# A change to a kernel

A Trainium2 kernel in raw Bass. Each change is traced through the code before it is run; then its result is given, and at the end why.

## The inputs

From the reference program:

~~~python
D_MODEL = 2048
BATCH = 1
SEQ = 256
DEPTH = 1
DEC_BATCH = 8
DEC_SEQ = 8
PAST_LEN = 1024
PAGE_SIZE = 128
HEAD_DIM = 64
A_HEADS = 16
A_PATTERNS = ((128, 1), (512, 4), (2048, 16))
A_WIN = max(w for w, _ in A_PATTERNS)
B_HEADS = 16
B_KV_HEADS = 2
B_GROUP = B_HEADS // B_KV_HEADS
B_WIN = 128
A_WIDTH = A_HEADS * HEAD_DIM
B_WIDTH = B_HEADS * HEAD_DIM
B_KV_WIDTH = B_KV_HEADS * HEAD_DIM
MIX_WIDTH = A_WIDTH + B_WIDTH
IN_WIDTH = 3 * A_WIDTH + B_WIDTH + 2 * B_KV_WIDTH
ATTN_SCALE = HEAD_DIM ** -0.5
N_BUCKETS = 32
MAX_EXACT = N_BUCKETS // 2
MAX_DISTANCE = A_WIN
MEM_LEN = 256
MEM_HEADS = 4
MEM_HEAD_DIM = 128
MEM_WIDTH = MEM_HEADS * MEM_HEAD_DIM
PEER_HEADS = 8
PEER_NKEYS = 128
PEER_EXPERTS = PEER_NKEYS * PEER_NKEYS
PEER_DKEY = 256
PEER_TOPK = 16
TOKEN_BLOCK = 128
BLK = 128
EPS = 1e-6
kernel_name = "hybrid_dilated_swa_peer_decoder_step"
~~~

The reference program's inputs, by name, type and shape:

~~~text
x_prompt: float32 [1, 256, 2048]
x_sample: float32 [8, 8, 2048]
cache_a_k: float32 [1, 8, 1024, 16, 64]
cache_a_v: float32 [1, 8, 1024, 16, 64]
cache_b_k: float32 [1, 8, 128, 2, 64]
cache_b_v: float32 [1, 8, 128, 2, 64]
cache_mem_k: float32 [1, 8, 256, 4, 128]
cache_mem_v: float32 [1, 8, 256, 4, 128]
mem_prompt: float32 [1, 256, 2048]
ln_mix: float32 [1, 2048]
w_in: float32 [1, 2048, 4352]
ln_a_out: float32 [1, 1024]
ln_b_out: float32 [1, 1024]
w_out: float32 [1, 2048, 2048]
b_sinks: float32 [1, 16]
rel_bias: float32 [32, 32]
ln_cross: float32 [1, 2048]
ln_mem: float32 [1, 2048]
w_cq: float32 [1, 2048, 512]
w_ckv: float32 [1, 2048, 1024]
w_co: float32 [1, 512, 2048]
ln_ffn: float32 [1, 2048]
w_pq: float32 [1, 2048, 2048]
sub_keys_1: float32 [1, 128, 128]
sub_keys_2: float32 [1, 128, 128]
expert_u: float32 [1, 16384, 2048]
expert_v: float32 [1, 16384, 2048]
ln_final: float32 [2048]
~~~

## The kernel

This version passes the check below. Parts that the changes do not touch are left out, as marked.

~~~python
import math
from contextlib import ExitStack
import numpy as np
import concourse.bass as bass
from concourse import mybir
F32 = mybir.dt.float32
U32 = mybir.dt.uint32
ALU = mybir.AluOpType
ACT = mybir.ActivationFunctionType
AX_X = mybir.AxisListType.X
P = 128
D = 2048
KT = D // P
NP_TOK, NS_TOK = 256, 64
NT = NP_TOK + NS_TOK
REQ, QPR = 8, 8
# ... lines 17 to 19 left out
MEM, MEM_HEADS, MEM_DH = 256, 4, 128
# ... lines 21 to 23 left out
T_QA, T_KA, T_QB, T_KB, T_VA, T_VB, T_IN = 0, 8, 16, 24, 25, 33, 34
# ... lines 25 to 31 left out
WR_N = 4
# ... lines 33 to 35 left out
URING, VRING = 3, 4
FEW = 16
REST = NT - P
DENSE = REST - FEW
NCH = NKEY
# ... lines 41 to 50 left out
FIRST_TILE, THE_REST = 0, 1
# ... lines 52 to 72 left out
OUT_WITH = {0: ((0, 1), (2, 3, 4)), 1: ((5, 6), (7, 8, 9)), 2: ((10, 11), (12, 13, 14)), 3: ((15,), ())}
# ... lines 74 to 87 left out
def build(nc, d):
    with ExitStack() as ctx:
        def sem(name):
            return ctx.enter_context(nc.semaphore(name))
# ... lines 92 to 96 left out
        HT = region("HT", KT * NT)
        BIG = region("BIG", NCH * DENSE + (URING + 2) * D)
        OT = BIG[:, 0:KT * NT]
        QK = BIG[:, 5120:16000]
# ... lines 101 to 107 left out
        ident, ones = const(P), const(P)
# ... lines 109 to 116 left out
        stat = const(80)
# ... lines 118 to 128 left out
        def norm_room(at, n):
            sq_g = BIG[:, at:at + 4 * n].rearrange("p (r t) -> p r t", r=4)
            acc_g = BIG[:, at + 4 * n:at + 6 * n].rearrange("p (r t) -> p r t", r=2)
            return sq_g, acc_g, BIG[:, at + 6 * n:at + 8 * n], BIG[:, at + 8 * n:at + 10 * n]
        sq2, acc2, rms2, rs2 = zip(norm_room(16832, P), norm_room(18112, REST))
        sq_own = [BIG[:, 32256 + k * P:32384 + k * P] if k < 4 else HT[:, 1392 + k * P:1520 + k * P] for k in range(KT)]
# ... lines 135 to 146 left out
        head_mask = HT[:, 1136:1392]
        qpad_a = [HT[:, 1392 + i * 256:1648 + i * 256] for i in range(2)]
        qpad_b = [HT[:, 3824 + i * 128:3952 + i * 128] for i in range(2)]
        kbT = HT[:, 4080:5104].rearrange("p (n u) -> p n u", n=REQ)
        vb = VB[:, :].rearrange("p (n w) -> p n w", n=REQ)
# ... lines 152 to 157 left out
        o_masked = VTF[:, 2176:2432]
        o_pair = VTF[:, 2688:2816]
        km_p, vm_p = BIG[:, 7680:8704], BIG[:, 8704:9728]
        qc = [HT[:, 1904:2416].rearrange("p (h t) -> p h t", h=4), BIG[:, 5120:5888].rearrange("p (h t) -> p h t", h=4)]
# ... lines 162 to 168 stand in the diff
        C = BIG[:, 0:NCH * DENSE]
        C_by = C.rearrange("p (c t) -> p c t", t=DENSE)
        h_few = BIG[:, NCH * DENSE:NCH * DENSE + D]
        u_ring = [BIG[:, NCH * DENSE + (1 + r) * D:NCH * DENSE + (2 + r) * D] for r in range(URING)]
        h_tok = BIG[:, NCH * DENSE + (URING + 1) * D:NCH * DENSE + (URING + 2) * D]
        v_ring = u_ring + [h_tok]
        qp = BIG[:, 0:KT * P].rearrange("p (f t) -> p f t", f=KT)
        qs = BIG[:, KT * P:KT * REST].rearrange("p (v z a t) -> p v z a t", v=PH // 2, z=2, a=2)
        sc = [BIG[:, 14784:16832], BIG[:, 16832:18880], BIG[:, 18880:19904]]
        tk = BIG[:, 20032:22336]
# ... lines 179 to 210 left out
        bank = [half[:, i * 512:(i + 1) * 512] for half in (low, big) for i in range(4)]
        GROUP, CROSS, FFN = 0, 1, 2
# ... lines 213 to 246 left out
        s_sS, s_smax, s_sexp, s_srd = sem("s_scores"), sem("s_max"), sem("s_exp"), sem("s_recip")
        s_sT, s_sTev, s_sO, s_sOev = sem("s_turned"), sem("s_turned_kept"), sem("s_out"), sem("s_pair")
        s_sP, s_sPev = sem("s_pair_turned"), sem("s_kept")
        s_memp = sem("mem_prompt_in")
# ... lines 251 to 253 left out
            return [sem(name + "_first"), sem(name + "_rest")]
        s_gsq, s_gadd, s_gss = both("group_squares"), both("group_squares_added"), both("group_square_sums")
        s_grms, s_grs, s_gh = both("group_rms"), both("group_inv_rms"), both("group_normed")
        s_xadd, s_qev, s_pev = both("stream_added"), both("cross_queries"), both("peer_queries")
# ... lines 258 to 263 stand in the diff
        s_dv, s_gx, s_gxe, s_idx = sem("dve_chain"), sem("gate_diff"), sem("gate_exp"), sem("experts_chosen")
        s_gates = sem("gates_ready")
        s_ug = [sem(f"u_in{r}") for r in range(URING)]
        s_vg = [sem(f"v_in{r}") for r in range(VRING)]
# ... lines 268 to 285 left out
        def chunk_wait(eng, c):
            eng.wait_ge(s_w[c % WR_N], 16 * (c // WR_N + 1))
        def stream_wait(eng, pos):
            eng.wait_ge(s_w[slot_at(pos)], arrivals(pos))
# ... lines 290 to 296 stand in the diff
            return bank[5 + v % 2 if v < V_REQ[0] else 7][:, 0:256]
        def values_out(v):
            return bank[5 + v % 2 if v < V_REQ[0] else 2 + v % 2][:, 0:P]
        def probsT_of(v):
            return probsT_c[0 if v < V_REQ[0] else 1][:, v % 2, :]
        @block.sync
        def _(sp):
            def mem_part(i):
                part = slice(i * 4 * MEM, (i + 1) * 4 * MEM)
# ... lines 306 to 320 left out
            with sp.Fori(0, 8) as i:
                for r in range(WR_N):
                    sp.wait_ge(s_used, i * WR_N + (C_IN + r - WR_N + 1))
                    sp.dma_start(WR[:, r * D:(r + 1) * D], d["wall"][bass.ds(i * WR_N + (C_IN + r), 1)].rearrange("o p w -> (o p) w")).then_inc(s_w[r], 16)
                    for name in ("ka", "va"):
                        src = d[name + "_flat"][bass.ds(i * WR_N + r, 1)].rearrange("o p w -> (o p) w")
                        dst = d[name + "_out"][bass.ds(i * WR_N + r, 1)].rearrange("o p w -> (o p) w")
                        sp.dma_start(dst, src).then_inc(s_copy, 16)
# ... lines 329 to 341 left out
            def mem_keys(g):
                sp.dma_start(km.rearrange("p (n w) -> p n w", n=4), d["kmT"][4 * g:4 * g + 4].rearrange("n p w -> p n w")).then_inc(s_km[g], 16)
            def mem_values(g):
                for n in range(4):
                    sp.dma_start(vm[n], d["vm"][4 * g + n]).then_inc(s_vm[g], 16)
            for chunk in STREAM:
# ... lines 348 to 350 left out
                    sp.wait_ge(s_used, FREED["out", 1, 15])
                    mem_keys(0)
                    mem_values(0)
                if before == POS["pq", 0, 10]:
# ... lines 355 to 361 stand in the diff
                else:
                    sp.wait_ge(s_used, FREED[STREAM[before - C_OUT]])
                slot = slot_at(pos)
                sp.dma_start(WR[:, slot * D:(slot + 1) * D], d["wall"][IN_WALL[stage] + f]).then_inc(s_w[slot], 16)
# ... lines 366 to 381 left out
        def _(pool):
# ... lines 383 to 390 left out
            pool.dma_start(kbT, d["kbT"].rearrange("p (n u) -> p n u", n=REQ)).then_inc(s_kb, 16)
            pool.dma_start(head_mask, d["head_mask"]).then_inc(s_mask, 16)
# ... lines 393 to 397 left out
            pool.dma_start(km_p, d["mk_out"]).then_inc(s_memp, 16)
            pool.dma_start(vm_p, d["mv_out"]).then_inc(s_memp, 16)
# ... lines 400 to 424 left out
        def _(act):
# ... lines 426 to 470 left out
            for n in range(2):
                act.wait_ge(s_used, W_IN)
                act.wait_ge(s_memrs, 2)
                nc.scalar.activation(mem_v[:, n * 512:(n + 1) * 512], bank[4 + n], ACT.Copy, scale=mem_rs_col[:, 2 * n:2 * n + 1]).then_inc(s_memev, 1)
# ... lines 475 to 477 left out
            for n in range(9):
# ... lines 479 to 483 left out
                nc.scalar.activation(VT[0:m, t, q * 512:q * 512 + w], bank[3 + n % 2][0:m, 0:w], ACT.Copy).then_inc(s_vtev, 1)
            def exp_p(p):
                pb, b = probs_p[:, p % 2], 16 * (p % 2)
                act.wait_ge(s_max, p + 1)
                for s in range(2):
                    for q, (lo, hi) in enumerate(((0, 256), (256, 384))):
                        c = b + 2 * s + q
                        ins = nc.scalar.activation(pb[:, s, lo:hi], pb[:, s, lo:hi], ACT.Exp, bias=stat[:, c:c + 1], scale=1.0, accum_out=stat[:, c + 4:c + 5])
                if p >= 8:
                    for s in range(2):
                        c, h = b + 2 * s, p % 8 + 8 * s
                        ins = nc.scalar.activation(stat[:, c + 8:c + 10], stat[:, c:c + 2], ACT.Exp, bias=sink_prompt[:, h:h + 1], scale=1.0)
                ins.then_inc(s_exp, 1)
            def turned_p(p):
                for s in range(2):
# ... lines 499 to 501 left out
                    nc.scalar.activation(probsT_p[:, s, :], bank[s][:, 0:384], ACT.Copy).then_inc(s_Tev, 1)
# ... lines 503 to 512 left out
            root(FIRST_TILE, GROUP)
            def exp_c(v):
                act.wait_ge(s_cmax, v + 1)
                if v >= 2:
                    act.wait_ge(s_cT, v - 1)
                nb = v % 2
# ... lines 519 to 526 stand in the diff
                act.wait_ge(s_smax, 2 * n + 1)
                nc.scalar.activation(s_a, s_a, ACT.Exp, bias=stat[:, b:b + 1], scale=1.0, accum_out=stat[:, b + 2:b + 3]).then_inc(s_sexp, 1)
                act.wait_ge(s_smax, 2 * n + 2)
                nc.scalar.activation(s_b, s_b, ACT.Exp, bias=stat[:, b + 1:b + 2], scale=1.0, accum_out=stat[:, b + 3:b + 4])
                nc.scalar.activation(stat[:, b + 4:b + 5], stat[:, b + 1:b + 2], ACT.Exp, bias=sink_sample, scale=1.0).then_inc(s_sexp, 1)
                act.wait_ge(s_sT, 3 * n + 1)
                nc.scalar.activation(pT_a[0:NEWK, 0:P], bank[2][0:NEWK, 0:P], ACT.Copy)
                nc.scalar.activation(pT_a[:, P:384], bank[2][:, P:384], ACT.Copy).then_inc(s_sTev, 1)
                act.wait_ge(s_sT, 3 * n + 2)
                nc.scalar.activation(pT_a[:, 384:896], bank[3][:, 0:512], ACT.Copy).then_inc(s_sTev, 1)
                act.wait_ge(s_sT, 3 * n + 3)
                nc.scalar.activation(pT_b[:, 0:P], bank[7][:, 256:384], ACT.Copy)
                nc.scalar.activation(pT_b[0:NEWK, P:2 * P], bank[7][0:NEWK, 384:512], ACT.Copy).then_inc(s_sTev, 1)
                for f in (*OUT_WITH[n][0], *OUT_WITH[n][1]) if n in OUT_WITH else ():
                    square(FIRST_TILE, CROSS, f)
                if n == 3:
                    root(FIRST_TILE, CROSS)
# ... lines 544 to 549 left out
            for k in range(4):
                square(FIRST_TILE, FFN, k)
            act.wait_ge(s_sPev, 4 * REQ)
            for k in range(12):
                square(FIRST_TILE, FFN, 4 + k)
                square(THE_REST, GROUP, k)
            root(FIRST_TILE, FFN)
# ... lines 557 to 559 left out
            def keep_query(g, f):
                act.wait_ge(s_used, DONE["pq", g, f])
                src = tile_out("pq", g, f)
                if g == FIRST_TILE:
                    nc.scalar.activation(qp_first[f], src, ACT.Copy).then_inc(s_pev[0], 1)
                else:
                    nc.scalar.activation(qp[:, f, :], src[:, 0:P], ACT.Copy)
                    nc.scalar.activation(qs[:, f // 2 % (PH // 2), f % 2, f // PH, :], src[:, P:REST], ACT.Copy).then_inc(s_pev[1], 1)
            def keep_scores(c):
                t, h, n = GROUPS[c]
                act.wait_ge(s_sc, c + 1)
                nc.scalar.activation(sc[t][:, h * 256:(h + n) * 256], key_bank(c)[:, 0:256 * n], ACT.Copy).then_inc(s_scev, 1)
            def keep_rows(i, to, src):
                act.wait_ge(s_xt, i)
                nc.scalar.activation(to, src, ACT.Copy).then_inc(s_ht, 1)
# ... lines 575 to 579 left out
            square(THE_REST, CROSS, 0)
            keep_rows(2, x_tok, rows_of(big))
            square(THE_REST, CROSS, 1)
            keep_scores(1)
            for k in range(2, 9):
                square(THE_REST, CROSS, k)
            for f in range(4, 8):
                keep_query(FIRST_TILE, f)
            for k in range(9, KT):
                square(THE_REST, CROSS, k)
                if k == 9:
                    keep_scores(2)
            keep_query(FIRST_TILE, 8)
            root(THE_REST, CROSS)
            keep_query(FIRST_TILE, 9)
            for it in range(7):
                if it < 6:
# ... lines 597 to 602 stand in the diff
            for k in range(KT):
                square(THE_REST, FFN, k)
            keep_query(FIRST_TILE, 14)
            root(THE_REST, FFN)
            keep_query(FIRST_TILE, 15)
            keep_scores(4)
            for f in range(KT):
                keep_query(THE_REST, f)
# ... lines 611 to 628 left out
            def weigh_hots(g):
                act.wait_ge(s_hot, g + 1)
                for j in range(4):
                    x = hot[0][g % 2][:, j]
                    nc.scalar.activation(x, x, ACT.Copy, scale=turned[2][:, 4 * g + j:4 * g + j + 1]).then_inc(s_weighed, 1)
            weigh_hots(0)
            weigh_hots(1)
            for c in range(MAP_LO, NCH):
                for g in maps_of(c):
# ... lines 638 to 640 left out
                    src = bank[4 + g % 4].rearrange("p (t c) -> p c t", t=4)[:, c:NCH, :]
                    nc.scalar.activation(C_by[:, c:NCH, 4 * g:4 * g + 4], src, ACT.Copy).then_inc(s_gcp, 1)
# ... lines 643 to 655 left out
            nc.scalar.activation(rows_of(junk), x_tok, ACT.Square, accum_out=stat[:, 40:41]).then_inc(s_ysq, 1)
            act.wait_ge(s_ysq, 1)
            nc.scalar.activation(stat[:, 43:44], stat[:, 40:41], ACT.Sqrt, bias=eps, scale=1.0 / D).then_inc(s_yrms, 1)
# ... lines 659 to 666 left out
        def _(dve):
# ... lines 668 to 680 left out
            def norm(which, x, gain, out, width):
# ... lines 682 to 687 left out
                for k in range(KT):
                    nc.vector.scalar_tensor_tensor(out=out[:, k * width:(k + 1) * width], in0=x[:, k * width:(k + 1) * width],
                                                   scalar=gain[:, k:k + 1], in1=rs[:, 0:width], op0=ALU.mult, op1=ALU.mult).then_inc(s_h, 1)
# ... lines 691 to 706 left out
            def group_norm(g, u, k):
# ... lines 708 to 710 left out
                nc.vector.scalar_tensor_tensor(out=out, in0=x[:, k * NT:(k + 1) * NT][:, COLS[g]],
                                               scalar=gain[:, k:k + 1], in1=rs2[g][:, at:at + WIDTH[g]], op0=ALU.mult, op1=ALU.mult).then_inc(s_gh[g], 1)
# ... lines 713 to 718 left out
            for k in range(KT):
                if k % 4 == 0:
                    dve.wait_ge(s_memx[k // 4], 16)
                nc.vector.tensor_scalar(mem_h[:, k * MEM:(k + 1) * MEM], mem_x[:, k * MEM:(k + 1) * MEM], G_MEM[:, k:k + 1], None, ALU.mult).then_inc(s_h, 1)
# ... lines 723 to 725 left out
            nc.vector.reciprocal(mem_rs, rms[:, 0:MEM]).then_inc(s_rs, 1)
# ... lines 727 to 729 left out
            for n in range(4):
                dve.wait_ge(s_used, n + 1)
                nc.vector.tensor_tensor(mem_kT[:, n * MEM:(n + 1) * MEM], bank[n % 2][:, 0:MEM], mem_rs, ALU.mult).then_inc(s_memev, 1)
            norm("mix", XT, G_MIX, HT, NT)
            dve.wait_ge(s_used, W_IN)
            with dve.Fori(0, 8) as i:
                for r in range(4):
                    dve.wait_ge(s_used, i * 4 + (W_IN + r + 1))
                    nc.vector.tensor_scalar(QK[:, bass.ds(i * (4 * NT) + r * NT, NT)], bank[r % 2][:, 0:NT], 1.0, None, ALU.mult).then_inc(s_ev, 1)
            for f in (T_IN - 2, T_IN - 1):
                dve.wait_ge(s_used, W_IN + f + 1)
                nc.vector.tensor_scalar(QK[:, f * NT:(f + 1) * NT], bank[f % 2][:, 0:NT], 1.0, None, ALU.mult).then_inc(s_ev, 1)
# ... lines 742 to 764 left out
            def step_p(p):
# ... lines 766 to 791 left out
                if last:
                    dve.wait_ge(s_dv, mr)
                    nc.vector.tensor_scalar(pl[:, 0, 0:256], pl[:, 0, 0:256], rd[:, 0:1], None, ALU.mult)
                    nc.vector.tensor_scalar(pl[:, 0, 256:384], pl[:, 0, 256:384], rd[:, 1:2], None, ALU.mult).then_inc(s_nrm, 1)
                if now:
                    dve.wait_ge(s_dv, m4)
                    mx = stat[:, b:b + 4]
                    if p >= 8:
                        sink = minus_sink[:, p % 8:p % 8 + 9:8].unsqueeze(2).broadcast_to([P, 2, 2])
                        nc.vector.scalar_tensor_tensor(out=by_block(mx), in0=by_block(t_max), scalar=-1.0, in1=sink, op0=ALU.mult, op1=ALU.min).then_inc(s_max, 1)
                    else:
                        nc.vector.tensor_scalar(mx, t_max, -1.0, None, ALU.mult).then_inc(s_max, 1)
                if last:
                    nc.vector.tensor_scalar(pl[:, 1, 0:256], pl[:, 1, 0:256], rd[:, 2:3], None, ALU.mult)
                    nc.vector.tensor_scalar(pl[:, 1, 256:384], pl[:, 1, 256:384], rd[:, 3:4], None, ALU.mult).then_inc(s_nrm, 1)
# ... lines 807 to 815 left out
            def pads(n):
# ... lines 817 to 823 left out
                for s in range(2):
                    rows = slice(64 * s, 64 * s + 64)
                    pa = qpad_a[n % 2][rows, :].rearrange("p (j c) -> p j c", c=32)[:, :, QPR * s:QPR * s + QPR]
                    nc.vector.tensor_copy(pa, src_a[rows, :, t0:t0 + QPR]).then_inc(s_qpad, 1)
                    pb = qpad_b[n % 2][rows, 64 * s:64 * s + 64].rearrange("p (j q) -> p j q", q=QPR)
                    nc.vector.tensor_copy(pb, src_b[rows, :, t0:t0 + QPR]).then_inc(s_qpad, 1)
            def softmax_s(n):
# ... lines 831 to 839 left out
                nc.vector.tensor_scalar(stat[:, b:b + 1], stat[:, 52:53], -1.0, None, ALU.mult).then_inc(s_smax, 1)
# ... lines 841 to 845 left out
                nc.vector.tensor_scalar(stat[:, b + 1:b + 2], stat[:, 53:54], sink_sample, -1.0, ALU.max, ALU.mult).then_inc(s_smax, 1)
            def pair_s(n):
                b = 16 + 8 * (n % 2)
                dve.wait_ge(s_sexp, 2 * n + 2)
                link(nc.vector.tensor_tensor(stat[:, b + 3:b + 4], stat[:, b + 3:b + 4], stat[:, b + 4:b + 5], ALU.add))
                link(nc.vector.reciprocal(stat[:, b + 5:b + 7], stat[:, b + 2:b + 4]))
                dve.wait_ge(s_vrused, 6 * n + 6)
                link(nc.vector.scalar_tensor_tensor(out=o_masked, in0=bank[4][:, 0:256], scalar=stat[:, b + 5:b + 6], in1=head_mask, op0=ALU.mult, op1=ALU.mult))
                if n:
                    dve.wait_ge(s_sP, n)
                nc.vector.tensor_reduce(o_pair[:, 0:64], o_masked.rearrange("p (h e) -> p e h", h=4), AX_X, ALU.add)
                dve.wait_ge(s_sO, n + 1)
                for s in range(2):
                    rows = slice(64 * s, 64 * s + 64)
                    ins = nc.vector.tensor_scalar(o_pair[rows, 64:128], bank[7][rows, 64 * s:64 * s + 64], stat[rows, b + 6:b + 7], None, ALU.mult)
                ins.then_inc(s_sOev, 1)
            def keep_s(n):
                dve.wait_ge(s_sP, n + 1)
                t0 = NP_TOK + QPR * n
                for m in range(2):
                    for s in range(2):
                        dst = OT[64 * s:64 * s + 64, m * 8 * NT:(m + 1) * 8 * NT].rearrange("p (j t) -> p j t", t=NT)[:, :, t0:t0 + QPR]
                        if m == 0:
                            src = bank[7][0:64, 128:256].rearrange("p (j a q) -> p j a q", a=2, q=QPR)[:, :, s, :]
                        else:
                            src = bank[7][64:128, 128 + 64 * s:192 + 64 * s].rearrange("p (j q) -> p j q", q=QPR)
                        nc.vector.tensor_copy(dst, src).then_inc(s_sPev, 1)
# ... lines 873 to 878 left out
            def keep_cross_query(g, f):
                dve.wait_ge(s_used, DONE["cq", g, f])
                nc.vector.tensor_copy(qc[g][:, f, :], tile_out("cq", g, f)).then_inc(s_qev[g], 1)
            def pads_c(r):
# ... lines 883 to 889 stand in the diff
                nb = v % 2
                dve.wait_ge(s_cS, v + 1)
                if v:
                    dve.wait_ge(s_cmax, v)
                link(nc.vector.tensor_reduce(stat[:, 56:57], score_out(v), AX_X, ALU.max))
                nc.vector.tensor_scalar(stat[:, 64 + nb:65 + nb], stat[:, 56:57], -MEM_SCALE, None, ALU.mult).then_inc(s_cmax, 1)
            def norm_c(v):
                nb = v % 2
                dve.wait_ge(s_cexp, v + 1)
# ... lines 899 to 915 stand in the diff
                group_norm(FIRST_TILE, GROUP, k)
            for n in range(REQ):
                with_scores, with_turn = OUT_WITH[n] if n in OUT_WITH else ((), ())
                if n + 2 < REQ:
# ... lines 920 to 922 left out
                else:
                    for f in with_scores:
                        add_to_stream(FIRST_TILE, CROSS, f)
                if n + 1 < REQ:
                    softmax_s(n + 1)
                if n:
                    for f in with_scores:
                        add_to_stream(FIRST_TILE, CROSS, f)
                for f in with_turn:
                    add_to_stream(FIRST_TILE, CROSS, f)
                for f in (*with_scores, *with_turn)[:-1] if n < 3 else ():
                    group_square(FIRST_TILE, CROSS, f)
                if n == 3:
                    group_square(FIRST_TILE, CROSS, 15)
                    group_inverse(FIRST_TILE, CROSS)
                    for k in range(KT):
                        group_norm(FIRST_TILE, CROSS, k)
# ... lines 940 to 942 left out
                if n in (6, 7):
                    out_c(2 * (n - 6))
                    out_c(2 * (n - 6) + 1)
# ... lines 946 to 1022 left out
            def weigh(t):
                n = HEADS_OF[t]
                dve.wait_ge(s_gxe, EXP_OF[t])
                link(nc.vector.tensor_reduce(stat[:, 60:60 + n], gexp[t], AX_X, ALU.add))
                link(nc.vector.reciprocal(stat[:, 68:68 + n], stat[:, 60:60 + n]))
                nc.vector.tensor_tensor(gate[t].rearrange("p (h k) -> p h k", h=n), gexp[t], stat[:, 68:68 + n].unsqueeze(2).broadcast_to([P, n, PK]), ALU.mult).then_inc(s_gates, 1)
            def u_dot(n):
                dve.wait_ge(s_ug[n % URING], 16 * (n // URING + 1))
                u = u_ring[n % URING]
                nc.vector.scalar_tensor_tensor(out=u, in0=u, scalar=1.0, in1=h_tok if n < SLOTS else h_few, op0=ALU.mult, op1=ALU.mult, accum_out=dots[:, n:n + 1]).then_inc(s_udot, 1)
            def v_row(n):
# ... lines 1034 to 1037 left out
                if n == 0:
                    nc.vector.tensor_scalar(h_few, row, weight, None, ALU.mult).then_inc(s_vsum, 1)
                elif n < FEW:
                    nc.vector.scalar_tensor_tensor(out=h_few, in0=row, scalar=weight, in1=h_few, op0=ALU.mult, op1=ALU.add).then_inc(s_vsum, 1)
                else:
                    nc.vector.scalar_tensor_tensor(out=x_tok, in0=rows_of(row), scalar=weight, in1=x_tok, op0=ALU.mult, op1=ALU.add).then_inc(s_vsum, 1)
# ... lines 1044 to 1048 left out
                u_dot(row[0])
                row[0] += 1
            for part in range(3):
                choose_part(0, part)
            for k in range(KT):
# ... lines 1054 to 1060 stand in the diff
                    choose_part(1, k - 1)
                if 10 <= k <= 12:
                    choose_part(2, k - 10)
                if k != 9:
                    next_row()
# ... lines 1066 to 1068 left out
            group_inverse(THE_REST, CROSS)
            for k in range(KT):
                group_norm(THE_REST, CROSS, k)
            for f in range(4):
                keep_cross_query(THE_REST, f)
                next_row()
            dve.wait_ge(s_qev[1], 4)
            pads_c(0)
            for it in range(9):
                v = 4 + it
                if 1 <= it <= 6:
                    norm_c(v - 1)
                if it < 6:
# ... lines 1082 to 1092 stand in the diff
                    group_square(THE_REST, FFN, k - 1)
                if k in (5, 10):
                    next_row()
            group_square(THE_REST, FFN, KT - 1)
            group_inverse(THE_REST, FFN)
            for k in range(KT):
                group_norm(THE_REST, FFN, k)
# ... lines 1100 to 1106 left out
            while row[0] < ROWS_BEFORE:
                n = row[0]
                if n % 3 == 0 and later:
                    choose_part(*later.pop(0))
                    if not later:
                        first = slice(0, FEW)
                        link(nc.vector.scalar_tensor_tensor(out=eidx_f[first], in0=exp_f[1][0][first], scalar=float(NKEY), in1=exp_f[1][1][first], op0=ALU.mult, op1=ALU.add))
# ... lines 1114 to 1134 left out
            def apply_gates(g):
# ... lines 1136 to 1138 left out
                src = bank[4 + g % 4].rearrange("p (t c) -> p c t", t=4)[:, 0:c, :]
                dst = C_by[:, 0:c, 4 * g:4 * g + 4]
                nc.vector.tensor_tensor(dst, dst, src, ALU.mult).then_inc(s_gmul, 1)
            def apply_late(c):
                dve.wait_ge(s_dev, c + 1)
                m = mapped(c)
                nc.vector.tensor_tensor(C_by[:, c, 0:m], C_by[:, c, 0:m], late[:, 0:m], ALU.mult).then_inc(s_tailmul, 1)
# ... lines 1146 to 1169 left out
            nc.vector.scalar_tensor_tensor(out=rows_of(h_tok), in0=x_tok, scalar=stat[:, 46:47], in1=rows_of(g_row), op0=ALU.mult, op1=ALU.mult).then_inc(s_y, 1)
# ... lines 1171 to 1178 left out
            for k in range(KT):
                x = XT_by[:, k, P:NT]
                nc.vector.scalar_tensor_tensor(out=x, in0=x, scalar=G_FIN[:, k:k + 1], in1=rs_f, op0=ALU.mult, op1=ALU.mult).then_inc(s_y, 1)
        @block.tensor
        def _(pe):
            def mm(out, lhsT, rhs, start=True, stop=True):
                return nc.tensor.matmul(out, lhsT, rhs, start=start, stop=stop, skip_group_check=True)
            def norm(which, width):
# ... lines 1187 to 1190 left out
                mm(bank[2][:, 0:width], ones, acc[0][:, 0:width]).then_inc(s_ss, 1)
            def group_sum(g, u):
                out, n = sum_out(g, u), WIDTH[g]
                if u == GROUP:
                    for j in range(2):
                        pe.wait_ge(s_gadd[g], 8 * (j + 1))
                        ins = mm(out[:, j * n:(j + 1) * n], ones, acc2[g][:, j])
                else:
                    pe.wait_ge(s_gadd[g], 16 * (u + 1 if g == THE_REST else u))
                    ins = mm(out, ones, acc2[g][:, 0])
                ins.then_inc(s_gss[g], 1)
            def own_group_sum():
                for k in range(KT):
                    pe.wait_ge(s_gsq[0], k + 1)
                    ins = mm(sum_out(FIRST_TILE, GROUP)[:, k // 8 * P:(k // 8 + 1) * P], ones, sq_own[k], start=(k % 8 == 0), stop=(k % 8 == 7))
                ins.then_inc(s_gss[0], 1)
# ... lines 1207 to 1253 left out
            for n in range(9):
# ... lines 1255 to 1259 left out
                for f in range(nf):
                    src = QK[:, (T_VA + 4 * q + f) * NT + t * P:(T_VA + 4 * q + f) * NT + t * P + m]
# ... lines 1262 to 1318 left out
            def scores_s(n):
                if n:
                    pe.wait_ge(s_smax, 2 * n)
                pe.wait_ge(s_qpad, 4 * n + 4)
                for half in range(2):
                    for j in KEY_ORDER[4 * half:4 * half + 4]:
                        pe.wait_ge(s_kr[j], 16 * (n + 1))
                        w = qpad_a[n % 2][:, 32 * j - 16 * half:32 * j - 16 * half + 32]
                        mm(bank[0][16 * (j - half):16 * (j - half) + 32, 0:320], w, kr[j][:, 0:320], start=(half == 0), stop=(half == 1))
                    for j in KEY_ORDER[4 * half:4 * half + 4]:
                        w = qpad_a[n % 2][:, 32 * j - 16 * half:32 * j - 16 * half + 32]
                        mm(bank[1][16 * (j - half):16 * (j - half) + 32, :], w, kr[j][:, 320:SW], start=(half == 0), stop=(half == 1)).then_inc(s_krused, 1)
                mm(bank[0][:, 320:320 + P], qpad_b[n % 2], kbT[:, n, :])
                mm(bank[0][:, 320 + P:512], qpad_b[n % 2], QK[:, T_KB * NT + NP_TOK:T_VA * NT]).then_inc(s_sS, 1)
            def turn_s(n):
                pe.wait_ge(s_sexp, 2 * n + 1)
                for b, (a, w) in enumerate(((0, 64), (64, 128), (192, 128), (320, 128), (448, 128), (576, 128), (704, 128))):
                    t, o = (2, b * P) if b < 3 else (3, (b - 3) * P)
                    ins = nc.tensor.transpose(bank[t][0:w, o:o + P], s_a[:, a:a + w], ident)
                    if b in (2, 6):
                        ins.then_inc(s_sT, 1)
                pe.wait_ge(s_sexp, 2 * n + 2)
                if n:
                    pe.wait_ge(s_sPev, 4 * n)
                nc.tensor.transpose(bank[7][:, 256:384], s_b[:, 0:P], ident)
                nc.tensor.transpose(bank[7][0:NEWK, 384:512], s_b[:, P:P + NEWK], ident).then_inc(s_sT, 1)
            def values_s(n):
                pe.wait_ge(s_sTev, 3 * n + 2)
                if n:
                    pe.wait_ge(s_sOev, n)
                else:
                    pe.wait_ge(s_padz, 3)
                for b in range(7):
                    if b:
                        pe.wait_ge(s_vr[b - 1], 16 * (n + 1))
                    for g in range(4):
                        v = VT[:, 2, g * 256:(g + 1) * 256] if b == 0 else vr[b - 1][:, g * 256:(g + 1) * 256]
                        ins = mm(bank[4][32 * g:32 * g + 32, 0:256], pT_a[:, b * P + 32 * g:b * P + 32 * g + 32], v, start=(b == 0), stop=(b == 6))
                    if b:
                        ins.then_inc(s_vrused, 1)
                pe.wait_ge(s_sTev, 3 * n + 3)
                mm(bank[7][:, 0:P], pT_b[:, 0:P], vb[:, n, :], start=True, stop=False)
                mm(bank[7][:, 0:P], pT_b[:, P:2 * P], VT[:, 2, 1024:VW], start=False, stop=True).then_inc(s_sO, 1)
            def pair_s(n):
                pe.wait_ge(s_sOev, n + 1)
                if n:
                    pe.wait_ge(s_sPev, 4 * n)
                nc.tensor.transpose(bank[7][:, 128:256], o_pair, ident).then_inc(s_sP, 1)
            def arrived(stage, g, f):
                return stream_wait(pe, POS[weights_of((stage, g, f))])
            def wide(stage, g, f, x, normed):
                at = arrived(stage, g, f)
                for k in range(KT):
# ... lines 1372 to 1374 left out
                    ins = mm(tile_out(stage, g, f), WR[:, at + k * P:at + (k + 1) * P], h, start=(k == 0), stop=(k == KT - 1))
                ins.then_inc(s_used, 1)
            def out_tile(g, f):
                if f >= 2 + g:
                    pe.wait_ge(s_xadd[g], f - 1 - g)
                wide("out", g, f, OT, 0)
            def cq_tile(g, f):
                if f < 2:
                    pe.wait_ge(s_xadd[g], KT)
                else:
                    pe.wait_ge(s_qev[g], f - 1)
                wide("cq", g, f, HT, KT)
            def co_tile(g, f):
                if f < 2 + g:
                    pe.wait_ge(s_cOev, V_ALL if g else V_REQ[0])
                else:
                    pe.wait_ge(s_xadd[g], KT + f - 1 - g)
                at = arrived("co", g, f) + f % 4 * 512
                for k in range(4):
                    ins = mm(tile_out("co", g, f), WR[:, at + k * P:at + (k + 1) * P], oc[g][:, k, :], start=(k == 0), stop=(k == 3))
                ins.then_inc(s_used, 1)
            def pq_tile(g, f):
                if f < 2:
                    pe.wait_ge(s_xadd[g], 2 * KT)
                else:
                    pe.wait_ge(s_pev[g], f - 1)
# ... lines 1401 to 1407 stand in the diff
                if v in V_REQ:
# ... lines 1409 to 1420 stand in the diff
                if v > V_REQ[0]:
                    pe.wait_ge(s_cTev, v)
                for b in range(2):
                    ins = nc.tensor.transpose(turn_out(v)[:, b * P:(b + 1) * P], probs_c[:, v % 2, b * P:(b + 1) * P], ident)
                ins.then_inc(s_cT, 1)
            def values_c(v):
                pe.wait_ge(s_cTev, v + 1)
                pT = probsT_of(v)
# ... lines 1429 to 1496 stand in the diff
                ins.then_inc(s_xt, 1)
            def key_scores(c):
                t, h, n = GROUPS[c]
                pe.wait_ge(s_pev[min(t, 1)], 2 * (h + n) if t == 0 else KT)
                for x in range(2 * n):
# ... lines 1502 to 1506 left out
                    ins = mm(key_bank(c)[:, x * P:(x + 1) * P], q, sub_keys[:, (x % 2) * NKEY:(x % 2 + 1) * NKEY])
                ins.then_inc(s_sc, 1)
            pe.wait_ge(s_grms[1], GROUP + 1)
# ... lines 1510 to 1514 left out
            pe.wait_ge(s_sPev, 4 * REQ)
            turn_rows(HT, NT)
            pe.wait_ge(s_sTev, 3 * REQ)
            out_tile(1, 0)
            pe.wait_ge(s_ht, 1)
            turn_rows(XT, NT)
            out_tile(1, 1)
            pe.wait_ge(s_ht, 2)
            key_scores(1)
            for f in range(2, 9):
                out_tile(1, f)
            for f in range(4, 8):
                pq_tile(0, f)
            out_tile(1, 9)
            key_scores(2)
            for f in range(10, KT):
                out_tile(1, f)
            pq_tile(0, 8)
            group_sum(THE_REST, CROSS)
            pq_tile(0, 9)
            for f in range(4):
                cq_tile(1, f)
            pe.wait_ge(s_qev[1], 4)
            pe.wait_ge(s_scev, 3)
            pe.wait_ge(s_grms[1], CROSS + 1)
            for it in range(8):
                if it < 6:
# ... lines 1542 to 1547 stand in the diff
                    pq_tile(0, 10 + it)
            pe.wait_ge(s_cexp, V_ALL)
            key_scores(3)
            for f in range(KT):
                co_tile(1, f)
            pq_tile(0, 14)
            group_sum(THE_REST, FFN)
            pq_tile(0, 15)
            key_scores(4)
            for f in range(KT):
                pq_tile(1, f)
                if f == 1:
                    pe.wait_ge(s_rep, 1)
                    pe.wait_ge(s_grms[1], FFN + 1)
                    pe.wait_ge(s_scev, OF_FIRST)
                    pe.wait_ge(s_cTev, V_ALL)
# ... lines 1564 to 1569 left out
            def dense_u(r, k):
                return mm(u_out[r], WR[:, slot_of(r) * D + k * P:slot_of(r) * D + (k + 1) * P], HT[:, k * NT + P + FEW:(k + 1) * NT], start=(k == 0), stop=(k == KT - 1))
# ... lines 1572 to 1597 left out
            def gate_maps(g):
# ... lines 1599 to 1602 left out
                for j in range(4):
                    pe.wait_ge(s_weighed, 4 * g + j + 1)
                    mm(bank[4 + g % 4][:, j * P:(j + 1) * P], hot[1][g % 2][:, j], hot[0][g % 2][:, j]).then_inc(s_gm, 1)
# ... lines 1606 to 1648 left out
            for at in range(KT):
                pe.wait_ge(s_fsq, at + 1)
                mm(final_sum, ones, sq_f[:, at % 4, :], start=(at == 0), stop=(at == KT - 1)).then_inc(s_fss, 1)
# ... lines 1652 to 1670 left out
def kernel(**inputs):
# ... lines 1672 to 1700 left out
        np.eye(P, dtype=f32), np.ones((P, P), f32), *gains, np.broadcast_to(sinks, (P, HEADS)),
# ... lines 1702 to 1724 left out
    head_mask = (np.arange(P)[:, None] // QPR % 4 == np.arange(256) // 64).astype(f32)
# ... lines 1726 to 1773 left out
~~~

## The check

Each version is built for the chip and then run in the instruction-level simulator with its race detector on. The run must end, and the outputs must be finite and agree with the reference within bounds. A version can fail by a data race, a semaphore race, a deadlock, NaN or inf, wrong values, a read of memory that it has not written, or a refusal by the build. The simulator fills memory that was never written with NaN and refuses most reads of bytes that still belong to an earlier tile.

## Change 1, to the kernel above

~~~diff
--- before.py
+++ after.py
@@ -162,7 +162,10 @@
         oc = [HT[:, 2416:2928].rearrange("p (h t) -> p h t", h=4), BIG[:, 5888:6656].rearrange("p (h t) -> p h t", h=4)]
         probs_c = BIG[:, 9728:10240].rearrange("p (b c) -> p b c", b=2)
         probsT_c = [BIG[:, at:at + 512].rearrange("p (b c) -> p b c", b=2) for at in (16000, 10240)]
-        qpad_c = BIG[:, 11264:13440]
+        qpad_c = BIG[:, 11264:11776].rearrange("p (n h c) -> p n h c", n=4, h=4)
+        own_head = BIG[:, 11776:12288].rearrange("p (h c) -> p h c", h=4)
+        o_req = BIG[:, 12288:12800]
+        is_head = stat[:, 76:80]
         km = BIG[:, 0:4096]
         vm = [BIG[:, at:at + 1024] for at in (4096, 13440, 22528, 23552)]
         qp_first = [BIG[:, at + f % 8 * P:at + (f % 8 + 1) * P] for at, lo in ((6656, 0), (16832, 8)) for f in range(lo, lo + 8)]
@@ -258,6 +261,7 @@
         s_cS, s_cmax, s_cexp, s_cnrm = sem("c_scores"), sem("c_max"), sem("c_exp"), sem("c_normed")
         s_cT, s_cTev, s_cO, s_cOev = sem("c_turned"), sem("c_turned_kept"), sem("c_out"), sem("c_kept")
         s_cpad = sem("c_pads")
+        s_cV, s_cVev = sem("c_request_values"), sem("c_request_values_kept")
         s_xt, s_ht = sem("tile0_turned"), sem("tile0_rows")
         s_grow = sem("gain_row_in")
         s_sc, s_scev = sem("k_scores"), sem("k_scores_kept")
@@ -290,7 +294,9 @@
             return slot_at(pos) * D
         block = ctx.enter_context(nc.Block())
         N_NORM = {"mem": 0, "mix": 1}
-        V_FIRST, V_REQ, V_REST, V_ALL = 0, (4, 9), 5, 10
+        V_FIRST, V_REQ, V_ALL = 0, (4, 8), 10
+        HEAD_OF = {0: 0, 1: 1, 2: 2, 3: 3, 5: 0, 6: 1, 7: 2, 9: 3}
+        KEPT = {v: i + 1 for i, v in enumerate((0, 1, 2, 3, 5, 4, 6, 7, 9, 8))}
         def score_out(v):
             return bank[5 + v % 2 if v < V_REQ[0] else 4 + v % 2 * 2][:, 0:256]
         def turn_out(v):
@@ -355,7 +361,7 @@
                     sp.wait_ge(s_cS, V_REQ[0] + 1)
                     mem_keys(1)
                 if before == POS["pq", 0, 12]:
-                    sp.wait_ge(s_cO, V_REQ[0] + 1)
+                    sp.wait_ge(s_cV, 1)
                     mem_values(1)
                 if before < C_OUT:
                     sp.wait_ge(s_max, (4, 8, HEADS, HEADS)[pos - C_OUT])
@@ -519,8 +525,10 @@
                 nc.scalar.activation(probs_c[:, nb, :], score_out(v), ACT.Exp, bias=stat[:, 64 + nb:65 + nb], scale=MEM_SCALE, accum_out=stat[:, 66 + nb:67 + nb]).then_inc(s_cexp, 1)
             def turned_c(v):
                 act.wait_ge(s_cT, v + 1)
-                if v >= 2:
-                    act.wait_ge(s_cO, v - 1)
+                if v - 2 in V_REQ:
+                    act.wait_ge(s_cV, V_REQ.index(v - 2) + 1)
+                elif v >= 2:
+                    act.wait_ge(s_cO, KEPT[v - 2])
                 nc.scalar.activation(probsT_of(v), turn_out(v), ACT.Copy).then_inc(s_cTev, 1)
             for n in range(REQ):
                 b = 16 + 8 * (n % 2)
@@ -597,6 +605,10 @@
                     exp_c(4 + it)
                 if it >= 1:
                     turned_c(4 + it - 1)
+                if 4 + it - 2 in V_REQ:
+                    r = V_REQ.index(4 + it - 2)
+                    act.wait_ge(s_cV, r + 1)
+                    nc.scalar.activation(o_req, bank[5], ACT.Copy).then_inc(s_cVev, 1)
                 if it < 4:
                     keep_query(FIRST_TILE, 10 + it)
             keep_scores(3)
@@ -883,7 +895,7 @@
                 if r:
                     dve.wait_ge(s_cS, V_REQ[0] + 1)
                 for h in range(4):
-                    dst = qpad_c.rearrange("p (n h c) -> p n h c", n=4, h=4)[:, :, h, 0:QPR]
+                    dst = qpad_c[:, :, h, QPR * h:QPR * (h + 1)]
                     src = qc[1][:, h, P + 32 * r:P + 32 * r + 32].rearrange("p (n q) -> p n q", q=QPR)
                     nc.vector.tensor_copy(dst, src).then_inc(s_cpad, 1)
             def max_c(v):
@@ -899,17 +911,17 @@
                 link(nc.vector.reciprocal(stat[:, 68 + nb:69 + nb], stat[:, 66 + nb:67 + nb]))
                 nc.vector.tensor_scalar(probs_c[:, nb, :], probs_c[:, nb, :], stat[:, 68 + nb:69 + nb], None, ALU.mult).then_inc(s_cnrm, 1)
             def out_c(v):
-                dve.wait_ge(s_cO, v + 1)
-                dst = oc[0][:, v, :] if v < V_REQ[0] else oc[1][:, v - V_REST, 0:P]
+                dve.wait_ge(s_cO, KEPT[v])
+                dst = oc[0][:, v, :] if v < V_REQ[0] else oc[1][:, HEAD_OF[v], 0:P]
                 nc.vector.tensor_copy(dst, values_out(v)).then_inc(s_cOev, 1)
-            def out_requests():
-                dve.wait_ge(s_cO, V_ALL)
-                for r in range(2):
-                    for h in range(4):
-                        src = bank[5][:, r * P:(r + 1) * P].rearrange("p (n h q) -> p n h q", n=4, h=4)[:, :, h, :]
-                        dst = oc[1][:, h, P + 32 * r:P + 32 * r + 32].rearrange("p (n q) -> p n q", q=QPR)
-                        ins = nc.vector.tensor_copy(dst, src)
-                    ins.then_inc(s_cOev, 1)
+            def out_requests(r):
+                dve.wait_ge(s_cO, KEPT[V_REQ[r]])
+                for h in range(4):
+                    src = bank[5][:, 0:P].rearrange("p (n h q) -> p n h q", n=4, h=4)[:, :, h, :]
+                    dst = oc[1][:, h, P + 32 * r:P + 32 * r + 32].rearrange("p (n q) -> p n q", q=QPR)
+                    ins = nc.vector.tensor_copy(dst, src)
+                ins.then_inc(s_cOev, 1)
+            nc.vector.tensor_copy(is_head, head_mask.rearrange("p (h e) -> p h e", h=4)[:, :, 0])
             softmax_s(0)
             group_inverse(FIRST_TILE, GROUP)
             for k in range(KT):
@@ -1054,7 +1066,9 @@
                 add_to_stream(THE_REST, CROSS, k)
                 group_square(THE_REST, CROSS, k)
                 if k == 0:
-                    nc.vector.memset(qpad_c, 0.0)
+                    nc.vector.memset(BIG[:, 11264:11776], 0.0)
+                    for h in range(4):
+                        nc.vector.tensor_scalar(own_head[:, h, :], ident, is_head[:, h:h + 1], None, ALU.mult)
                     link(nc.vector.tensor_reduce(pick, ident.rearrange("p (h t) -> p t h", t=FEW), AX_X, ALU.add))
                     dve.wait_ge(s_ht, 1)
                 if 1 <= k <= 3:
@@ -1082,11 +1096,14 @@
                     max_c(v)
                 if it == 1:
                     pads_c(1)
-                if 4 <= it <= 7:
+                if 4 <= it <= 6:
                     out_c(v - 3)
+                if it == 4:
+                    out_requests(0)
                 if it < 7:
                     next_row()
-            out_requests()
+            out_c(9)
+            out_requests(1)
             for k in range(KT):
                 add_to_stream(THE_REST, FFN, k)
                 if k:
@@ -1401,7 +1418,7 @@
                 wide("pq", g, f, HT, 2 * KT)
             def scores_c(v):
                 if V_FIRST + 2 <= v < V_REQ[0]:
-                    pe.wait_ge(s_cOev, v - 1)
+                    pe.wait_ge(s_cOev, KEPT[v - 2])
                 elif v >= V_REQ[0] + 2:
                     pe.wait_ge(s_cexp, v - 1)
                 o = score_out(v)
@@ -1409,12 +1426,13 @@
                     r = V_REQ.index(v)
                     pe.wait_ge(s_km[r], 16)
                     pe.wait_ge(s_cpad, 4 * r + 4)
-                    for m in range(16):
-                        ins = mm(o, qpad_c[:, m * P:(m + 1) * P], km[:, m * MEM:(m + 1) * MEM], start=(m == 0), stop=(m == 15))
+                    for h in range(4):
+                        for n in range(4):
+                            ins = mm(o[32 * n:32 * n + 32, :], qpad_c[:, n, h, :], km[:, (4 * n + h) * MEM:(4 * n + h + 1) * MEM], start=(h == 0), stop=(h == 3))
                     ins.then_inc(s_cS, 1)
                 else:
-                    q = qc[0][:, v, :] if v < V_REQ[0] else qc[1][:, v - V_REST, 0:P]
-                    h = v if v < V_REQ[0] else v - V_REST
+                    h = HEAD_OF[v]
+                    q = qc[0][:, h, :] if v < V_REQ[0] else qc[1][:, h, 0:P]
                     mm(o, q, km_p[:, h * MEM:(h + 1) * MEM]).then_inc(s_cS, 1)
             def turn_c(v):
                 pe.wait_ge(s_cnrm, v + 1)
@@ -1429,68 +1447,24 @@
                 if v in V_REQ:
                     r = V_REQ.index(v)
                     pe.wait_ge(s_vm[r], 4 * 16)
-                    for n in range(4):
-                        for h in range(4):
-                            m = 4 * n + h
-                            for b in range(2):
-                                ins = mm(bank[5][:, r * P + m * 8:r * P + m * 8 + 8], vm[n][:, b * 512 + h * P:][:, 0:P], pT[:, b * P + m * 8:b * P + m * 8 + 8], start=(b == 0), stop=(b == 1))
+                    if r:
+                        pe.wait_ge(s_cOev, KEPT[V_REQ[0]])
+                    for b in range(2):
+                        for n in range(4):
+                            ins = mm(bank[5][32 * n:32 * n + 32, :], pT[:, b * P + 32 * n:b * P + 32 * n + 32], vm[n][:, b * 512:(b + 1) * 512], start=(b == 0), stop=(b == 1))
+                    ins.then_inc(s_cV, 1)
                 else:
-                    if v >= V_REST + 2:
-                        pe.wait_ge(s_cOev, v - 2)
-                    h = v if v < V_REQ[0] else v - V_REST
+                    if v in (7, 9):
+                        pe.wait_ge(s_cOev, KEPT[5 if v == 7 else 7])
+                    h = HEAD_OF[v]
                     for b in range(2):
                         ins = mm(values_out(v), vm_p[:, b * 512 + h * P:b * 512 + (h + 1) * P], pT[:, b * P:(b + 1) * P], start=(b == 0), stop=(b == 1))
+                    ins.then_inc(s_cO, 1)
+            def own_values_c(r):
+                pe.wait_ge(s_cVev, r + 1)
+                for h in range(4):
+                    ins = mm(bank[5][:, 0:P], o_req[:, h * P:(h + 1) * P], own_head[:, h, :], start=(h == 0), stop=(h == 3))
                 ins.then_inc(s_cO, 1)
-            scores_s(0)
-            own_group_sum()
-            for n in range(REQ):
-                with_scores, with_turn = OUT_WITH[n] if n in OUT_WITH else ((), ())
-                if n == 0:
-                    for f in with_scores:
-                        out_tile(FIRST_TILE, f)
-                if n + 1 < REQ:
-                    scores_s(n + 1)
-                if n:
-                    pair_s(n - 1)
-                    for f in with_scores:
-                        out_tile(FIRST_TILE, f)
-                if n == 4:
-                    cq_tile(FIRST_TILE, 0)
-                    cq_tile(FIRST_TILE, 1)
-                if n == 5:
-                    pe.wait_ge(s_qev[0], 4)
-                    pe.wait_ge(s_memp, 32)
-                    scores_c(0)
-                    scores_c(1)
-                if n in (6, 7):
-                    values_c(2 * (n - 6))
-                    values_c(2 * (n - 6) + 1)
-                turn_s(n)
-                for f in with_turn:
-                    out_tile(FIRST_TILE, f)
-                if n == 3:
-                    group_sum(FIRST_TILE, CROSS)
-                if n == 4:
-                    cq_tile(FIRST_TILE, 2)
-                    cq_tile(FIRST_TILE, 3)
-                if n == 6:
-                    scores_c(2)
-                    scores_c(3)
-                if n == 7:
-                    for f in range(4):
-                        co_tile(FIRST_TILE, f)
-                values_s(n)
-                if n in (5, 6):
-                    turn_c(2 * (n - 5))
-                    turn_c(2 * (n - 5) + 1)
-            for f in range(4, 7):
-                co_tile(FIRST_TILE, f)
-            pair_s(REQ - 1)
-            for f in range(7, KT):
-                co_tile(FIRST_TILE, f)
-            group_sum(FIRST_TILE, FFN)
-            pe.wait_ge(s_smax, 2 * REQ)
-            group_sum(THE_REST, GROUP)
             def turn_rows(x, width):
                 for k in range(KT):
                     ins = nc.tensor.transpose(big[:, k * P:(k + 1) * P], x[:, k * width:k * width + P], ident)
@@ -1542,6 +1516,8 @@
                     scores_c(4 + it)
                 if it >= 2:
                     values_c(4 + it - 2)
+                if 4 + it - 3 in V_REQ:
+                    own_values_c(V_REQ.index(4 + it - 3))
                 if 1 <= it <= 6:
                     turn_c(4 + it - 1)
                 if it < 4:
~~~

### Trace

1. Hunks in order.
- Layout: `qpad_c` shrinks to `BIG[:, 11264:11776]` as n=4, h=4, c=32. New: `own_head` at 11776:12288, `o_req` at 12288:12800, `is_head = stat[:, 76:80]`.
- Semaphores `s_cV` and `s_cVev` are added.
- `V_REQ` becomes (4, 8); `V_REST` is replaced by `HEAD_OF` and `KEPT`.
- SP waits for `s_cV` 1 before `mem_values(1)`.
- ACT `turned_c` waits on `s_cV` or `s_cO` at `KEPT`; a copy of `bank[5]` to `o_req` increments `s_cVev`.
- DVE: `pads_c` writes columns QPR*h; `out_c` and `out_requests(r)` use `KEPT`; `is_head` is copied; `own_head` is built at k == 0; the cross loop is rescheduled.
- PE: `scores_c` has 32-column request matmuls; `values_c` writes bank 5 in 32-row pieces; `own_values_c` is new; a long run of calls from `scores_s(0)` to `group_sum(THE_REST, GROUP)` is deleted; the it loop calls `own_values_c`.

2. Layout. The old `qpad_c` ran 11264:13440, and all three new pieces end at 12800, inside it. `vm[1]` starts at 13440. For `is_head`, the printed users of `stat` near it are 64 to 69 and `stat[:, 68:68 + n]` in `weigh`. With eight heads that ends at 76, so 76:80 lies beyond it, inside `const(80)`.

3. Does `KEPT` agree with the PE order of `s_cO`? In the it loop, it=2 runs `values_c(4)` (`s_cV` to 1). At it=3, `values_c(5)` raises `s_cO` to 5 and `own_values_c(0)` raises it to 6. it=4 gives v=6 at 7, it=5 gives v=7 at 8, it=6 gives v=8 (`s_cV` to 2), it=7 gives v=9 at 9 and then `own_values_c(1)` at 10. `KEPT` says 5:5, 4:6, 6:7, 7:8, 9:9, 8:10. These agree, provided that v=0..3 have already put four increments into `s_cO`.

4. The DVE side. it=4 has v=8: `out_c(5)` makes `s_cOev` 5, and `out_requests(0)` makes it 6. it=5 and it=6 do `out_c(6)` and `out_c(7)`, to 8. After the loop come `out_c(9)` and `out_requests(1)`, to 10. This is the same order, again assuming four from the first tile. The wait on `V_ALL` in `co_tile` with g=1 needs 10.

5. Request matmul legality. In `scores_c`, `o[32 * n:32 * n + 32, :]` starts at partitions 0, 32, 64 and 96, and the stationary operand `qpad_c[:, n, h, :]` has 32 columns. The TensorE page of the Trainium skill gives the output's start partition as the column tile, at 0/32/64/96, so these fit. In `values_c` the moving operand is 512 wide and `bank[5]` is 512 fp32, one bank. The start flag falls on the first matmul of each quadrant; the PSUM page of the Trainium skill says that the clear covers the bank and the quadrants written, so the four groups do not clear each other.

6. Request values. Row 32n+8h+q of `bank[5]` holds all 512 value columns; `own_head[:, h, :]` is `ident` with rows scaled by `is_head`, which keeps the rows whose query head is h. The product `o_req[:, h*P:]`.T @ own_head therefore selects head h for its own columns, summed over four h. `out_requests` reads them as (n h q). The arithmetic is consistent.

7. `is_head` reads `head_mask`, which is loaded by `pool.dma_start(head_mask, d["head_mask"]).then_inc(s_mask, 16)`. The printed line before `softmax_s(0)` has no wait. Lines 873 to 878 are left out, so whether DVE has already waited for `s_mask` is not shown. This remains possible, not established.

8. Now the deleted block. The last hunk part removes, as minus lines, `scores_s(0)`, `own_group_sum()`, `for n in range(REQ):` with its whole body, the `co_tile(FIRST_TILE, f)` calls, `pair_s(REQ - 1)`, `group_sum(FIRST_TILE, FFN)`, `pe.wait_ge(s_smax, 2 * REQ)` and `group_sum(THE_REST, GROUP)`. Are they put back? The plus lines of that hunk are the new `values_c` body and `own_values_c`, followed directly by the context line `def turn_rows(x, width):`. The hunk header, 68 lines to 24, fits a plain loss. The next hunk adds only the `own_values_c` call. The functions stay defined, but no printed line calls `scores_s`, `turn_s`, `values_s` or PE's `pair_s`.

9. Which waits go with the lost increments?
- `s_sT` is incremented only in `turn_s`. ACT's loop has `act.wait_ge(s_sT, 3 * n + 1)`: for n=0 it needs 1 and the value stays 0.
- `s_vrused` is incremented in `values_s`. DVE's `pair_s(0)` has `dve.wait_ge(s_vrused, 6 * n + 6)`: it needs 6 and gets 0.
- `s_sP` comes from PE's `pair_s`. DVE's `keep_s(0)` needs 1.
- `s_gss[0]` for the first group sum came from `own_group_sum`; the ACT body that waits for it is left out.
- `s_sO`, `s_krused`, first-tile `s_used`, and `s_cS`/`s_cO` for v=0..3 go too.

10. Can PE go round? After the definitions it meets `pe.wait_ge(s_grms[1], GROUP + 1)`. The root for the second tile's group comes on ACT, whose program order puts the decode loop ahead of the THE_REST squares (`square(THE_REST, GROUP, k)` comes after `act.wait_ge(s_sPev, 4 * REQ)`). ACT stops in the loop at n=0, on `s_smax` 1 at the latest on `s_sT` 1. Further on, PE has `pe.wait_ge(s_sPev, 4 * REQ)`, needing 32, and `s_sPev` comes only from `keep_s`, which waits for `s_sP`. So PE cannot pass that either, whatever lines 1510 to 1514 hold.

11. Could something else raise these semaphores? The quoted waits belong to sites whose printed producers are exactly the uncalled functions. The loop for n from 0 to 7 cannot finish its first trip on ACT: no middle or last trip is reached.

12. Weighing. The new cross-attention code traces cleanly in counts, shapes and flags, apart from the unshown mask wait, a race only if it is missing. The loss of PE's decode loop holds on every schedule: ACT waits for `s_sT` 1, DVE for `s_vrused` 6, PE for `s_grms[1]` or `s_sPev` 32, and none can move. Nothing in the new operands suggests a refusal by the build. The forecast is a deadlock.

Verdict before the run: it deadlocks (chance of passing: 2 in 100).

### Result

The version deadlocked.

~~~text
DeadlockException: Deadlock detected!
simulate(): machine quiescent with 17 timeline(s) still parked — deadlock:
  The program has branches, so an instruction said to be still to come may never run.
  Core 0: PL is stuck at I-475 (DMACopy, kernel.py:410): keys_used (Sem155) is 0 and must be >= 1. Nothing found on this core adds to
~~~

## Trying a fix

Steps 8 and 9 found this. The message, cut after "adds to", shows PL needing `keys_used` >= 1 at 0: likely `s_krused`, raised in the uncalled `scores_s`. The deleted calls must return, between `own_values_c` and `turn_rows`, so every lost increment comes back.

~~~diff
--- before.py
+++ after.py
@@ -1466,4 +1466,54 @@
                     ins = mm(bank[5][:, 0:P], o_req[:, h * P:(h + 1) * P], own_head[:, h, :], start=(h == 0), stop=(h == 3))
                 ins.then_inc(s_cO, 1)
+            scores_s(0)
+            own_group_sum()
+            for n in range(REQ):
+                with_scores, with_turn = OUT_WITH[n] if n in OUT_WITH else ((), ())
+                if n == 0:
+                    for f in with_scores:
+                        out_tile(FIRST_TILE, f)
+                if n + 1 < REQ:
+                    scores_s(n + 1)
+                if n:
+                    pair_s(n - 1)
+                    for f in with_scores:
+                        out_tile(FIRST_TILE, f)
+                if n == 4:
+                    cq_tile(FIRST_TILE, 0)
+                    cq_tile(FIRST_TILE, 1)
+                if n == 5:
+                    pe.wait_ge(s_qev[0], 4)
+                    pe.wait_ge(s_memp, 32)
+                    scores_c(0)
+                    scores_c(1)
+                if n in (6, 7):
+                    values_c(2 * (n - 6))
+                    values_c(2 * (n - 6) + 1)
+                turn_s(n)
+                for f in with_turn:
+                    out_tile(FIRST_TILE, f)
+                if n == 3:
+                    group_sum(FIRST_TILE, CROSS)
+                if n == 4:
+                    cq_tile(FIRST_TILE, 2)
+                    cq_tile(FIRST_TILE, 3)
+                if n == 6:
+                    scores_c(2)
+                    scores_c(3)
+                if n == 7:
+                    for f in range(4):
+                        co_tile(FIRST_TILE, f)
+                values_s(n)
+                if n in (5, 6):
+                    turn_c(2 * (n - 5))
+                    turn_c(2 * (n - 5) + 1)
+            for f in range(4, 7):
+                co_tile(FIRST_TILE, f)
+            pair_s(REQ - 1)
+            for f in range(7, KT):
+                co_tile(FIRST_TILE, f)
+            group_sum(FIRST_TILE, FFN)
+            pe.wait_ge(s_smax, 2 * REQ)
+            group_sum(THE_REST, GROUP)
             def turn_rows(x, width):
                 for k in range(KT):
~~~

The restored calls supply the missing increments, and v=0..3 put four counts into `s_cO` before the second tile. `KEPT` then matches both the PE and the DVE order up to 10. The deadlock had hidden the whole new request path: the reuse of bank 5, the space of `o_req` and `own_head`, and the unshown wait for `head_mask`. The printed waits cover the first; a pass is likely. Chance of passing: 85 in 100.

The patched version passed the check.

The pass confirms that returning PE's driver ends the deadlock; it was not run on a chip. The patch cures the fault, adds no wait that the kernel before the change did not hold, and keeps the change's request layout, `KEPT` and `own_values_c`. The hunks were only run together, so none is proven alone. That `keys_used` is `s_krused` was a likely reading: its declaration and the line where Pool waits are left out. The forecast left the `head_mask` wait open. That the deadlock had hidden this wait is not shown either: the `is_head` copy stands ahead of `softmax_s(0)`, so it may have run before the machine stopped. The printed waits cover only the request path's own uses of `bank[5]`; which tiles use it through `tile_out` and `key_bank` rests on left-out lines.

## Why change 1 failed

The deciding rule is from the code and the message: an unmet wait with no remaining increment never passes. The function definitions stayed, but a definition issues no instruction; only its call does. The kernel before the change held these same calls, which kept the waits satisfiable. A chip would hang too; the Trainium skill's page on debugging hangs lists unsatisfiable semaphore waits as a cause.

The trace in hindsight. Step 8 decided it, by noticing that the deleted driver is not put back, and step 9 tied waits to it. Step 9 lists `s_krused` among the lost increments but follows `s_sT`, `s_vrused` and `s_sP` instead. Its "first-tile `s_used`" is too wide: the change removes the calls for the first tile's `out`, `cq` and `co` tiles, while the `pq_tile(0, f)` calls stay in the code.

Step 11 is false in "printed producers are exactly the uncalled functions": `s_sPev`, waited on in step 10, is incremented by DVE's `keep_s`, whose own printed wait is on `s_sP`.

Step 10 rests on left-out lines for where `s_grms[1]` is raised, and step 7 on left-out lines for `s_mask`. Steps 10 and 12 also fix where ACT and DVE stop without support: ACT meets `root(FIRST_TILE, GROUP)` before its loop, and DVE meets `softmax_s(0)` and `group_inverse(FIRST_TILE, GROUP)` before its own. Their bodies are left out or partly so, and they likely wait for work of the deleted driver, so both engines may stop earlier than those steps say. The deadlock is the same.

The patched version keeps the `is_head` copy and the new cross-attention code and passes, so the simulator found no fault in what steps 2 to 7 traced, with the mask wait of step 7 still unshown.

To carry over. When a hunk that rewrites a function also removes lines after it, check whether those lines were top-level calls; for each lost call, list the semaphores it increments and the waits on other engines that no other instruction can then meet.
